# A change to a kernel

A Trainium2 kernel in raw Bass. Each change is traced through the code before it is run; then its result is given, and at the end why.

## The inputs

From the reference program:

~~~python
D_MODEL = 2048
BATCH = 1
SEQ = 256
DEPTH = 1
DILATED_GROUPS = ((128, 1), (512, 4), (2048, 16))
N_ATTN_GROUPS = len(DILATED_GROUPS)
HEADS_PER_GROUP = 4
HEAD_DIM = 128
N_ATTN_HEADS = N_ATTN_GROUPS * HEADS_PER_GROUP
QKV_W = N_ATTN_HEADS * HEAD_DIM
ATTN_OUT = HEADS_PER_GROUP * HEAD_DIM
REL_BUCKETS = 32
REL_MAX_DIST = 2048
D_INNER = 2 * D_MODEL
SSM_HEAD_DIM = 64
SSM_HEADS = D_INNER // SSM_HEAD_DIM
SSM_GROUPS = 8
HEADS_PER_SSM_GROUP = SSM_HEADS // SSM_GROUPS
D_STATE = 128
CONV_K = 4
CHUNK = 128
CONV_DIM = D_INNER + 2 * SSM_GROUPS * D_STATE
D_FF = ((8 * D_MODEL // 3 + 255) // 256) * 256
SPLITS = (QKV_W, QKV_W, QKV_W, D_INNER, CONV_DIM, SSM_HEADS, D_MODEL, D_MODEL)
N_IN = sum(SPLITS)
EPS = 1e-6
BRANCH_WIDTH = D_MODEL // 2
N_BRANCH = 3
PLE_DIM = 256
NORM_EPS = 1e-6
LRU_BLOCK = 64
LRU_BLOCKS = BRANCH_WIDTH // LRU_BLOCK
CONV_WIDTH = 4
LRU_C = 8.0
NSA_HEADS = BRANCH_WIDTH // HEAD_DIM
NSA_KV_HEADS = 2
CMP_BLOCK = 32
CMP_STRIDE = 16
def setup_inputs(seed=0):
    out = dict(first_inputs(seed))
    for name, value in second_inputs(seed + 1).items():
        if name != "x":
            out[name + "_2"] = value
    return out
def setup_inputs(seed=0):
    import zlib
    import numpy as np
    out = dict(_drawn_inputs(seed))
    spreads = {}
    factors = {'b_mod': 3.621,
     'conv_b': 8.0,
     'd_skip': 4.404,
     'ssm_norm_w': 3.161,
     'conv_b_2': 2.744,
     'lru_ba_2': 52.161,
     'lru_bx_2': 22.084,
     'cmp_pos_2': 8.0,
     'nsa_q_gain_2': 8.0,
     'nsa_k_gain_2': 8.0,
     'fox_q_gain_2': 8.0,
     'fox_k_gain_2': 8.0}
    for name, (base, spread) in spreads.items():
        noise = np.random.default_rng([zlib.crc32(name.encode()), seed]).standard_normal(out[name].shape)
        drawn = base * np.exp(spread * noise) if base else spread * noise
        out[name] = jnp.asarray(drawn.astype(out[name].dtype))
    for name, factor in factors.items():
        out[name] = (out[name] * factor).astype(out[name].dtype)
    return out
~~~

## The kernel

This version passes the check below. Parts that the changes do not touch are left out, as marked.

~~~python
from contextlib import ExitStack
import numpy as np
import concourse.bass as bass
from concourse import mybir
F32 = mybir.dt.float32
F32R = mybir.dt.float32r
ALU = mybir.AluOpType
ACT = mybir.ActivationFunctionType
AX = mybir.AxisListType
P = 128
S = 256
D = 2048
# ... lines 13 to 36 left out
CST = [
    ("c", 16), ("bmod", 96), ("n1", 16), ("n2", 16), ("fin", 16), ("cw", 48 * 4), ("cb", 48),
    ("dtb", 1), ("alog", 1), ("dsk", 32), ("ssmn", 32), ("rel", 12),
# ... lines 40 to 55 left out
def first_and_second_block(nc, w16, w11, wm, cst_d, onehot, xt, pt, wab, cw2, out):
    ctx = ExitStack()
    with ctx:
        BASE = 16512
        CSTB = BASE + 98304
        W = CSTB + 9216
        def sb(name, shape, offset, dt=F32):
            return nc.alloc_sbuf_tensor_at(name, shape, dt, offset=offset)
        def sem(name):
            return ctx.enter_context(nc.semaphore(name))
        raw = sb("raw", [P, 4, 16, P], BASE)
        wlo = sb("wlo", [P, 4, 16, P], BASE, F32R)
        whi = sb("whi", [P, 4, 16, P], BASE + 32768, F32R)
        act2 = sb("act2", [P, DT, 2, S], BASE + 65536, F32R)
# ... lines 70 to 73 left out
        dtn = sb("dtn", [P, 2, 64], CSTB + 6272)
        acn = sb("acn", [P, 2, 64], CSTB + 6784)
        decn = sb("decn", [P, 64], CSTB + 7296)
        gain1 = sb("gain1", [P, DT], CSTB + 7552)
        gain2 = sb("gain2", [P, DT], CSTB + 7616)
        mx = sb("mx", [P, 2, 4], CSTB + 7680)
        nmx = sb("nmx", [P, 2, 4], CSTB + 7712)
        sums = sb("sums", [P, 2, 4], CSTB + 7744)
        rsum = sb("rsum", [P, 2, 4], CSTB + 7776)
        cact = sb("cact", [P, 16], CSTB + 7808)
        aneg = sb("aneg", [P, 1], CSTB + 7872)
        nudge = sb("nudge", [P, 8], CSTB + 7904)
        spl = sb("spl", [P, 8], CSTB + 7936)
        rstd = sb("rstd", [P, S], CSTB + 8192)
        def C(name, a=0, n=1):
            return cst[:, CO[name] + a:CO[name] + a + n]
        def Cd(name, a):
            return cst[:, CO[name] + a:CO[name] + a + 1]
        ident = C("ident", 0, 128)
        xT = sb("xT", [P, DT, S], W)
        sqT = sb("sqT", [P, 4, S], W + 16384)
        mraw_a = sb("mraw_a", [P, 4, 4, 512], W + 36864)
        mraw_b = sb("mraw_b", [P, 4, 4, 512], W + 57344)
        mraw_w = sb("mraw_w", [P, 2, 4, 512], W)
        mraw_c = sb("mraw_c", [P, 2, 4, 512], W + 73728)
        macc = sb("macc", [P, 512], W + 98304)
        macp = sb("macp", [P, 512], W + 100352)
        mraw_s = sb("mraw_s", [P, 1, 4, 512], W + 32768)
        macs = sb("macs", [P, 512], W + 45056)
        cz = sb("cz", [P, 16, 32], W + 69632)
        e0T = sb("e0T", [P, DT, S], W + 73728)
        mraw_x = sb("mraw_x", [P, 2, 4, 512], W + 20480)
        sqX = sb("sqX", [P, DT, S], BASE + 65536)
        p_in = sb("p_in", [P, 2, S], W + 90112)
        p2 = sb("p2", [P, 2, 2, S], W + 92160, F32R)
        p_hi, p_lo = p2[:, :, 0, :], p2[:, :, 1, :]
        qkv = sb("qkv", [P, 36, S], W)
        vnat = sb("vnat", [P, 2, 12, P], W + 36864)
        att2 = sb("att2", [P, 4, 2, S], W + 49152, F32R)
        att_hi, att_lo = att2[:, :, 0, :], att2[:, :, 1, :]
        dtr = sb("dtr", [64, S], W + 57344)
        dts = sb("dts", [64, 6, S], W + 58368)
        biasT = sb("biasT", [P, 2, 3, S], W + 75776)
        lgt = sb("lgt", [P, 2, 4, S], W + 81920)
        pT = sb("pT", [P, 2, 8, P], W + 90112)
# ... lines 119 to 126 stand in the diff
        Z = W + 57344
        ub = sb("ub", [P, 2, 259], Z)
        cv = sb("cv", [P, 2, S], Z + 2080)
        bct = sb("bct", [P, 2, 2, S], Z + 4128)
        xs = sb("xs", [P, 2, 4, S], Z + 8224)
        sz = sb("sz", [P, 4, S], Z + 16416)
        acb = sb("acb", [P, 8, 2, P], Z + 20512)
        dec = sb("dec", [P, 8, 2, P], Z + 28704)
        xdt = sb("xdt", [P, 2, 512], Z + 36896)
        xdd = sb("xdd", [P, 512], Z + 40992)
        st0 = sb("st0", [P, 512], Z + 43040)
        cbm = sb("cbm", [P, 2, P], Z + 45088)
        bnat = sb("bnat", [P, P], Z + 46112)
        accA = sb("accA", [P, DT, S], W + 16384)
        mg2 = sb("mg2", [P, DT, 2, S], W + 59392, F32R)
        mg_hi, mg_lo = mg2[:, :, 0, :], mg2[:, :, 1, :]
        tm = sb("tm", [P, 4, S], W + 92160)
        t2 = sb("t2", [P, 2, S], W + 96256)
        x1 = sb("x1", [P, DT, S], W + 32768)
        SW = S + 2
        uh2 = [sb(f"uh2_{n}", [P, 8, SW], W + o, F32R) for n, o in enumerate((16512, 0))]
        ul2 = [sb(f"ul2_{n}", [P, 8, S], W + o, F32R) for n, o in enumerate((49152, 8256))]
        xq = sb("xq", [P, 3, S], W + 24768)
        sqw = sb("sqw", [P, 2, S], W + 27840)
        nx = sb("nx", [P, 8, S], W + 59392)
        hid2 = sb("hid2", [P, FF_T, 2, S], W, F32R)
        hid_hi, hid_lo = hid2[:, :, 0, :], hid2[:, :, 1, :]
        tf = sb("tf", [P, 4, S], W + 90112)
        hf = sb("hf", [P, 2, S], W + 94208)
        xr = sb("xr", [P, 4, S], W + 98304)
        ssum = sb("ssum", [P, 2, S], W + 96256)
        x2T = sb("x2T", [P, DT, S], W + 49152)
        root3 = sb("root3", [P, S], W + 12288)
        accM = sb("accM", [P, DT, S], W + 16384)
        yb2 = sb("yb2", [P, 8, 2, S], W + 32768, F32R)
        yb_hi, yb_lo = yb2[:, :, 0, :], yb2[:, :, 1, :]
        R2 = W + 49152
        stat = sb("stat", [P, 6, S], R2)
        tm2 = sb("tm2", [P, 4, S], W + 98304)
        t3 = sb("t3", [P, 2, S], W + 102400)
        uc = sb("uc", [P, 8, S], R2 + 20480)
        gl = sb("gl", [P, 8, S], W + 16384)
        lw = sb("lw", [P, 4, S], R2 + 32768)
        LT = [sb(f"lt{i}", [P, 4, S], o) for i, o in enumerate((W + 8192, R2 + 28672))]
        LR, LI = ([sb(f"{n}{i}", [P, 4, S], W + o + (24576 if i else 0)) for i in range(2)] for n, o in (("lr", 0), ("li", 4096)))
# ... lines 172 to 203 left out
        pw = ctx.enter_context(nc.psum_tensor("pw", [P, 6, 512], F32))
# ... lines 205 to 209 left out
        br_d = nc.dram_tensor("br_d", [4, 3 * 512], F32, kind="Internal").ap()
        bw_d = nc.dram_tensor("bw_d", [4, P, 3 * 512], F32, kind="Internal").ap()
# ... lines 212 to 225 left out
        quarter = sem("quarter")
        quarter_hi = sem("quarter_hi")
# ... lines 228 to 239 left out
        brow_mm, brow_ev, brow_st = sem("brow_mm"), sem("brow_ev"), sem("brow_st")
        oneh_in = sem("oneh_in")
# ... lines 242 to 406 left out
        def _(pe):
# ... lines 408 to 466 left out
                for q in range(4):
                    pe.wait_ge(quarter_lo, 4 * n + q + 1)
                    for i in range(3):
                        if q == 0:
                            pe.wait_ge(lo_done, c + i + 1)
                        for k in range(4 * q, 4 * q + 4):
                            wh, wl = whi[:, (c + i) % 4, k, :], wlo[:, (c + i) % 4, k, :]
                            acc = acc_of(e + i)
                            pe.matmul(acc, wh, act_hi[:, k, :], start=k == 0 and i < 2, stop=False, skip_group_check=True)
                            pe.matmul(acc, wh, act_lo[:, k, :], start=False, stop=False, skip_group_check=True)
                            mm = pe.matmul(acc, wl, act_hi[:, k, :], start=False, stop=k == 15, skip_group_check=True)
                        if q == 3:
                            mm.then_inc(used, 2)
            def mod_block(n):
                pe.wait_ge(macc_ok, n + 1)
                if n >= 8:
                    pe.wait_ge(mod_ok, n)
                sums = mod_sums(n)
                for j in range(4):
                    mm = pe.matmul(sums[:, j:j + 1], MACC[n][:, j * P:(j + 1) * P], ones[:, 0:1], start=True, stop=True)
                mm.then_inc(mod_mm, 1)
            def mod_rows(n, j):
                if j == 0 and n >= 2:
                    pe.wait_ge(mod_ok, n - 1)
                pe.wait_ge(*mod_landed(4 * n + j))
                for k in range(4):
                    mm = pe.matmul(MBANK[n % 2][32 * k:32 * k + 32, :], cz[:, 4 * j + k, :], mod_slot(4 * n + j)[:, k, :],
                                   start=j == 0, stop=j == 3)
                mm.then_inc(mod_used, 1)
            def rms_summed(n, cols, src=ssum[:, :, :].rearrange("p a n -> p (a n)")):
                pe.wait_ge(rq, n)
                pe.matmul(pw[:, 4, 0:cols], ones[:, :], src[:, 0:cols], start=True, stop=True).then_inc(rm, 1)
            def halves(c, e, rhs, kts, ms=1, hs=range(2), last=1):
                pe.wait_ge(lo_done, c + 1)
                for h in hs:
                    n = 8 // kts // ms
                    for r in range(n):
                        eh = e + (h * n + r)
                        if eh >= 2:
                            pe.wait_ge(*out_of(eh - 1))
                        for m in range(ms):
                            for k in range(kts):
                                kk = 8 * h + (r * ms + m) * kts + k
                                x2 = rhs(k)
                                acc = accp[:, eh % 2, m * S:(m + 1) * S]
                                mm = product(acc, whi[:, c % 4, kk, :], wlo[:, c % 4, kk, :], x2, k == 0, k == kts - 1, False)
# ... lines 513 to 518 stand in the diff
            for j in range(4):
                mod_rows(0, j)
            embed = lambda h: halves(C0["ple"] + 1, E0["ple"] + 4, lambda k: p2[:, k], 2, ms=2, hs=(h,), last=3)
            embed(0)
            mod_block(0)
# ... lines 524 to 529 stand in the diff
                    quarters(10)
                    quarters(11)
                    continue
                n = 2 * q + 2
                if q == 0:
                    embed(1)
                for j in range(4):
                    mod_rows(n, j)
                if q == 0:
                    pe.wait_ge(*out_of(8))
                quarters(3 * q + 1)
                mod_block(n)
                for j in range(4):
                    mod_rows(n + 1, j)
                mod_block(n + 1)
                if q == 0:
                    pe.wait_ge(rv, 1)
                quarters(3 * q + 2)
            for c in range(C0["qkv"], C0["gs"]):
                e = E0["qkv"] + c - C0["qkv"]
                chunk(c, e, acts, after={E0["qkv"]: E0["qs"] + 6, E0["qkv"] + 1: E0["qs"] + 8}.get(e))
# ... lines 551 to 561 stand in the diff
            for n in range(6):
                if n >= 2:
                    pe.wait_ge(tp_ev, n - 1)
                for m in range(2):
                    for t in range(2):
                        mm = pe.transpose(pw[:, 4 + n % 2, (2 * m + t) * P:(2 * m + t + 1) * P],
                                          qkv[:, 24 + 2 * n + m, t * P:(t + 1) * P], ident)
                mm.then_inc(tp_mm, 1)
# ... lines 570 to 578 stand in the diff
                    mm = pe.matmul(flat[:, g * S:g * S + nk], qkv[:, 4 * g + j, q * P:(q + 1) * P],
                                   qkv[:, 12 + 4 * g + j, 0:nk], start=True, stop=True)
                mm.then_inc(aL, 1)
            def turn(u):
                j, q = UNITS[u]
                pe.wait_ge(aB, u + 1)
                if u:
                    pe.wait_ge(aC, u)
                flat = pw[:, 2:4, :].rearrange("p b n -> p (b n)")
                for g in range(3):
                    for t in range(q + 1):
                        mm = pe.transpose(flat[:, (2 * g + t) * P:(2 * g + t + 1) * P],
                                          lgt[:, u % 2, g, t * P:(t + 1) * P], ident)
                mm.then_inc(aT, 1)
            def values(u):
                j, q = UNITS[u]
                pe.wait_ge(aC, u + 1)
                if u:
                    pe.wait_ge(aF, u)
                else:
                    pe.wait_ge(tp_ev, 6)
                n = 0
                for g in range(3):
                    for t in range(q + 1):
                        n += 1
                        mm = pe.matmul(pw[:, 4, 0:P], vnat[:, t, 4 * g + j, :], pT[:, u % 2, 2 * g + t, :],
                                       start=n == 1, stop=n == 3 * (q + 1))
                mm.then_inc(aO, 1)
            gs_chunk(1)
            logits(0)
            gs_chunk(2)
            for u in range(8):
                if u + 1 < 8:
                    logits(u + 1)
                for c in GS[u][1:]:
                    gs_chunk(c - 1)
                if u:
                    values(u - 1)
                gs_chunk(GS[u][-1])
                turn(u)
            values(7)
            pe.wait_ge(dt_ex, 1)
            pe.wait_ge(aA, 8)
            for t in range(2):
                pe.transpose(pw[:, 0, 64 * t:64 * t + 64], dts[:, 0, t * P:(t + 1) * P], ident[0:64, 0:64])
                pe.transpose(pw[:, 0, 128 + 64 * t:192 + 64 * t], dts[:, 1, t * P:(t + 1) * P], ident[0:64, 0:64])
# ... lines 625 to 835 left out
            def att_logits(b):
# ... lines 837 to 843 left out
                for r in range(4):
# ... lines 845 to 850 left out
                    if kind == 3:
                        mm = pe.matmul(o, nudge[:, h:h + 1].to_broadcast([P, P]), zf[:, 0:n], start=False, stop=True)
# ... lines 853 to 913 left out
                    head_sum(6 + c // 2)
                if c >= 18 and c % 2 == 0:
                    pe.wait_ge(*out_of(E0["fx"] + c))
                    transposes([fx[:, c - 2, :], fx[:, c - 1, :]], c // 2 - 1)
            attention(NSA_B, len(BATCH), "b")
            for n in range(16, 24):
                branch_chunk("b", n)
            for c in range(8):
                chunk(C0["fg"] + c, E0["fg"] + c, acts)
            for n in range(24):
                branch_chunk("c", n)
            merged2 = lambda k: m2_2[:, k]
            pe.wait_ge(m2_ok, 1)
            sixteen("w2", merged2, late(merged2, 15, acts_ok, 8), {8: lambda: rms_summed(4, S, sqF[:, 0, :])})
            pe.wait_ge(h_ok, 1)
            sixteen("pg", acts, late(acts, 15, h_ok, 2))
        @block.scalar
        def _(act):
            def hi(c):
                if c >= CHUNKS:
                    return
                act.wait_ge(raw_in[c % 4], c // 4 * 16 + 16)
                if c >= 4:
                    act.wait_ge(used, 2 * (c - 4) + 2)
                k = KFO if C0["fo"] <= c < C0["lx"] else 16
                act.activation(whi[:, c % 4, 0:k, :], raw[:, c % 4, 0:k, :], ACT.Copy).then_inc(hi_done, 1)
            def split_hi(c):
                hi(c + 1)
            def take(c, e, out, func=ACT.Copy, n=S, rows=P, **kw):
                act.wait_ge(used, 2 * (c + SHARED[e]) + 2)
                bank, half = REGION[e]
                act.activation(out, accp[0:rows, bank, half * S:half * S + n], func, **kw).then_inc(evac, 1)
            def root(n, o, v):
                act.wait_ge(rv, n)
                act.activation(o, v, ACT.Sqrt).then_inc(rs, 1)
            LN = {"n": 0}
            def inverse_root(o, v, t, scale=1.0, bias=None):
                kw = {} if bias is None else {"bias": bias}
                LN["n"] += 1
                act.activation(t, v, ACT.Ln, scale=scale, **kw).then_inc(ln_ok, 1)
                return LN["n"], lambda: act.activation(o, t, ACT.Exp, scale=-0.5)
            def log_root(n, o, v, t):
                act.wait_ge(rv, n)
                count, finish = inverse_root(o, v, t)
                act.wait_ge(ln_ok, count)
# ... lines 959 to 964 stand in the diff
            act.wait_ge(x_in, 16)
            act.activation(sqX[:, 8:16, :], xT[:, 8:16, :], ACT.Square).then_inc(e_sq, 1)
# ... lines 967 to 972 stand in the diff
                act.activation(act_hi[:, t, :], src[:, t, :] if src is not nx else nx[:, wide(n % 2, 4), :], ACT.Copy).then_inc(quarter_hi, 1)
            def mod_copy(n):
                act.wait_ge(mod_used, 4 * n + 4)
                if n >= 2:
                    act.wait_ge(mod_mm, n - 1)
                act.activation(MACC[n][:, :], MBANK[n % 2], ACT.Copy).then_inc(macc_ok, 1)
            hi(1)
            def embed_take(c, h):
                act.wait_ge(used, 2 * (C0["ple"] + c) + h + 1)
                for r in range(2):
                    m = 8 * c + 4 * h + 2 * r
                    act.activation(e0T[:, m:m + 2, :], accp[:, r, :].rearrange("p (m n) -> p m n", m=2), ACT.Copy).then_inc(evac, 1)
            embed_take(0, 0)
            embed_take(0, 1)
            root(1, rstd[:, :], sqT[:, 0, :])
            mod_copy(0)
            hi(C0["qs"])
            embed_take(1, 0)
            mod_copy(1)
            for q in range(4):
                c = C0["qs"] + 3 * q
                hi_quarter(q, xT)
                hi(c + 1)
                if q == 0:
                    embed_take(1, 1)
                hi(c + 2)
                if q < 3:
                    mod_copy(2 * q + 2)
                    hi(c + 3)
                    mod_copy(2 * q + 3)
# ... lines 1003 to 1008 stand in the diff
                for i in range(4 * g, 4 * g + 4):
                    act.activation(qkv[:, i, :], QACC[i], ACT.Copy).then_inc(evac, 1)
                if g == 0:
                    hi(C0["qkv"] + 1)
            for c in range(C0["qkv"], C0["dt"]):
# ... lines 1014 to 1030 stand in the diff
                split_hi(C0["gs"] + c + 1)
                take(C0["gs"] + c, E0["gs"] + c, gsb[:, c % 8, :], ACT.Sigmoid)
                if c % 4 == 3:
                    n = c // 4
                    act.wait_ge(*out_of(E0["gs"] + c + 1))
                    if n:
                        act.wait_ge(gs_st, 16 * n)
# ... lines 1038 to 1046 stand in the diff
                               pw[:, 4 + n % 2, :].rearrange("p (m t d) -> p m t d", m=2, t=2),
                               ACT.Copy).then_inc(tp_ev, 1)
            def bias(u):
                j, q = UNITS[u]
                nk = P * (q + 1)
                src = bass.AP(tensor=bw_d.tensor, offset=bw_d.offset + j * P * 1536 + 255 - P * q,
                              ap=[[1535, P], [512, 3], [1, nk]])
                act.dma_start(biasT[:, u % 2, :, 0:nk], src).then_inc(bias_in[u % 2], 16)
            gs_take(1)
            act.wait_ge(brow_st, 80)
            bias(0)
            gs_take(2)
            act.wait_ge(ac_ok, 1)
            act.activation(dts[:, 2, 0:P], dts[:, 2, 0:P], ACT.Exp).then_inc(dt_ex, 1)
            act.dma_start(ac_d.rearrange("g (r n) -> (g r) n", r=8), dts[:, 1, :]).then_inc(ac_st, 16)
            for u in range(8):
                if u + 1 < 8:
                    if u:
                        act.wait_ge(aA, u)
                    bias(u + 1)
                j, q = UNITS[u]
                act.wait_ge(aA, u + 1)
                act.activation(lgt[:, u % 2, 0:3, 0:P * (q + 1)], lgt[:, u % 2, 0:3, 0:P * (q + 1)], ACT.Exp,
                               bias=nmx[:, u % 2, 0:1], accum_out=sums[:, u % 2, 0:1]).then_inc(aX, 1)
                for c in GS[u]:
                    gs_take(c)
                act.wait_ge(aT, u + 1)
                if u >= 2:
                    act.wait_ge(aO, u - 1)
                flat = pw[:, 2:4, :].rearrange("p b n -> p (b n)")
                act.activation(pT[:, u % 2, 0:6, :].rearrange("p (g t) n -> p g t n", t=2)[:, :, 0:q + 1, :],
                               flat[:, 0:768].rearrange("p (g t n) -> p g t n", g=3, t=2)[:, :, 0:q + 1, :],
                               ACT.Copy).then_inc(aC, 1)
            act.wait_ge(gs_st, 64)
            act.wait_ge(ac_st, 16)
            def group(i, h, gg):
                g = 4 * h + gg + 2 * i
                ph = f"ssm{h}"
                act.wait_ge(y_ev, 4 * g + 1)
                act.dma_start(acb[:, :, :, :].rearrange("p r t n -> p (r t n)"),
                              ac_d[one(g), :].to_broadcast([P, 2048])).then_inc(acb_in, 16)
                for j in range(10):
                    c, e = C0[ph] + 10 * gg + j + 20 * i, E0[ph] + 10 * gg + j + 20 * i
                    if j or g % 4 == 0:
                        split_hi(c + 1)
                    if 1 <= j <= 6:
# ... lines 1093 to 1102 left out
                    if j == 2 and g % 4:
                        act.wait_ge(y_sc, deferred(g - 1))
                        act.activation(y_hi[:, wide((g - 1) % 4, 4), :], sz[:, :, :], ACT.Copy).then_inc(y_h, 1)
# ... lines 1106 to 1108 left out
                    if j == 9:
                        act.wait_ge(s0_mm, g + 1)
                        act.activation(st0[:, :], pw[:, 2, :], ACT.Copy).then_inc(s0_ev, 1)
# ... lines 1112 to 1141 left out
            for c in range(4):
                split_hi(C0["ap"] + c + 1)
                for h in range(2):
                    act.wait_ge(used, 2 * (C0["ap"] + c) + h + 1)
                    act.activation(accA[:, 4 * c + 2 * h:4 * c + 2 * h + 2, :],
                                   accp[:, (E0["ap"] + 2 * c + h) % 2, :].rearrange("p (m n) -> p m n", m=2),
                                   ACT.Copy).then_inc(evac, 1)
# ... lines 1149 to 1169 left out
            def unnormed(j):
                act.wait_ge(*out_of(E0["wo"] + j + 1))
                act.activation(sqw[:, j % 2, :], x1[:, j, :], ACT.Square)
                act.activation(uh2[j // 8][:, j % 8, 0:S], x1[:, j, :], ACT.Copy, scale=gain2[:, one(j)]).then_inc(u_hi, 1)
# ... lines 1174 to 1200 left out
            def out_tile(n):
                act.wait_ge(*out_of(E0["fo"] + n + 1))
                act.activation(act_hi[:, n, :], xr[:, n % 4, :], ACT.Copy, scale=lcon[:, n // 8, n % 8:n % 8 + 1]).then_inc(u_hi, 1)
# ... lines 1204 to 1227 left out
            def branch_take(ph, n):
                split_hi(C0["br" + ph] + n + 1)
                if n % 3 < 2:
# ... lines 1231 to 1237 left out
                    take(C0["br" + ph] + n, E0["br" + ph] + n // 3 * 4 + n % 3, tm2[:, m % 4, :], ACT.Sigmoid,
                         bias=C("b2", B2["mg" + ph] + m))
            def gate_take(ph, t):
# ... lines 1241 to 1246 left out
                take(C0[ph] + t, E0[ph] + t, tm2[:, t % 4, :], ACT.Silu, bias=C("b2", B2[ph] + t))
# ... lines 1248 to 1256 left out
            for j in range(8):
# ... lines 1258 to 1261 left out
                take(c, e, gl[:, j, :], ACT.Silu, bias=C("b2", B2["lg"] + j))
                if j % 4 == 2:
# ... lines 1264 to 1266 left out
                    for t in range(4):
                        ins = act.activation(la[:, t, :], lr[:, t, :], ACT.Exp, scale=lcon[:, 4, 4 * i + t:4 * i + t + 1])
                    ins.then_inc(lru_e, 1)
                if j % 4 == 1:
# ... lines 1271 to 1273 left out
                    for t in range(4):
                        act.activation(lr[:, t, :], pw[:, t, 0:S], ACT.Sigmoid, bias=C("ba", 4 * i + t))
                        ins = act.activation(li[:, t, :], pw[:, t, S:2 * S], ACT.Sigmoid, bias=C("bx", 4 * i + t))
                    ins.then_inc(lru_g, 1)
# ... lines 1278 to 1281 left out
            take(c, e, zf[:, :], ACT.Identity, bias=C("b2", B2["bf"]))
# ... lines 1283 to 1298 left out
            for c in range(20):
# ... lines 1300 to 1307 left out
                take(C0["nq"] + c, E0["nq"] + c, nk[:, c, :], ACT.Identity, bias=C("b2", B2["nq"] + c))
# ... lines 1309 to 1315 left out
            act.activation(hc[:, :, :, :].rearrange("p x m n -> p (x m n)"), pw[:, 4, 0:120], ACT.Copy).then_inc(hct_ev, 1)
            branch_take("a", 0)
            def copy_out(n, dst):
                act.wait_ge(tp_mm, n + 1)
                act.activation(dst.rearrange("p t m d -> p m t d"),
                               pw[:, 2 + n % 2, :].rearrange("p (m t d) -> p m t d", m=2, t=2), ACT.Copy).then_inc(tp_ev, 1)
            act.wait_ge(kc_mm, 1)
            act.activation(kcT[:, :], pw[:, 0, 0:30], ACT.Copy)
            act.activation(kcs[:, 0, :], pw[:, 0, 0:30], ACT.Square).then_inc(hq, 1)
            act.activation(vcn[:, :, :].rearrange("p a n -> p (a n)"), pw[0:15, 1, 0:256], ACT.Copy).then_inc(kc_ev, 1)
# ... lines 1326 to 1329 left out
            def attention(b0, b1, ph):
                for b in range(b0, b1):
# ... lines 1332 to 1335 left out
                    for r in range(4):
                        kw = {"accum_out": sums[:, b % 2, r:r + 1]} if kind else {}
                        ins = act.activation(l[:, r, 0:n], l[:, r, 0:n], ACT.Exp, bias=nmx[:, b % 2, r:r + 1], **kw)
                    ins.then_inc(aX, 1)
# ... lines 1340 to 1346 left out
                    act.activation(pt[0:rows, :, 0:k, :],
                                   pw[0:rows, 2:4, :].rearrange("p b (r t n) -> p (b r) t n", r=2, t=2)[:, :, 0:k, :],
                                   ACT.Copy).then_inc(aC, 1)
# ... lines 1350 to 1357 left out
            for c in range(25):
# ... lines 1359 to 1367 left out
                if c < 24:
                    take(C0["fx"] + c, E0["fx"] + c, fx[:, c, :], ACT.Identity, bias=C("b2", B2["fx"] + c))
# ... lines 1370 to 1393 left out
        def _(dve):
# ... lines 1395 to 1436 left out
            def mod_piece(m):
# ... lines 1438 to 1441 left out
                for k in range(4):
                    a = 4 * j + k
                    if a == 0:
                        ins = dve.tensor_scalar(acc[:, :], src[:, 0, :], cact[:, 0:1], None, ALU.mult)
                    else:
                        ins = dve.scalar_tensor_tensor(acc[:, :], src[:, k, :], cact[:, a:a + 1], acc[:, :], ALU.mult, ALU.add)
                    if k < 3:
                        dve.drain()
                ins.then_inc(mod_used, 1)
# ... lines 1451 to 1454 left out
            def mod_finish(n):
                dve.wait_ge(mod_mm, n + 1)
                b = MORDER[n]
                dve.tensor_tensor(modT[:, 4 * b:4 * b + 4], mod_sums(n)[:, 0:4], C("bmod", 4 * b, 4), ALU.add).then_inc(mod_ok, 1)
# ... lines 1459 to 1498 left out
            def modulate(m, src, gain, norm, sh, sc):
# ... lines 1500 to 1503 left out
                for k in range(4 * m, 4 * m + 4):
                    ins = dve.tensor_scalar(src[:, k, :], src[:, k, :], gain[:, k:k + 1], modT[:, sh + k:sh + k + 1],
                                            ALU.mult, ALU.add)
                ins.then_inc(quarter, 1)
# ... lines 1508 to 1521 left out
            lo(1)
            rms_root(1, pw[:, 4, 0:S], sqT[:, 1, :], D, sems=((rm, 1), rv, (rs, 1), sqT[:, 2, :], sqT[:, 0, :]))
            for m in range(4):
                dve.tensor_tensor(xT[:, 4 * m:4 * m + 4, :], xT[:, 4 * m:4 * m + 4, :],
                                  rstd[:, :].rearrange("p (a n) -> p a n", a=1).to_broadcast([P, 4, S]), ALU.mult)
            for q in range(4):
                c = C0["qs"] + 3 * q
                mod_finish(2 * q)
                lo(c)
                mod_finish(2 * q + 1)
                modulate(q, xT, gain1, C("n1", 0, 16), 0, 16)
                low_quarter(q, xT)
                if q == 3:
                    dve.drain().then_inc(acts_ok, 1)
                lo(c + 1)
                lo(c + 2)
            lo(C0["qkv"])
            lo(C0["qkv"] + 1)
            for c in range(C0["qkv"], C0["dt"]):
                split_lo(c + 1)
                ride(c)
                e = E0["qkv"] + c - C0["qkv"]
                add(c, e, qkv[:, 12 + c - C0["qkv"], :])
            split_lo(C0["gs"])
            dve.wait_ge(used, 2 * C0["dt"] + 2)
            dve.tensor_reduce(dtr[:, :], accp[0:64, 0, :].rearrange("p (a n) -> p n a", a=2), AX.X, ALU.add).then_inc(summed, 1)
            dve.drain()
            dve.tensor_scalar(dtr[:, :], dtr[:, :], C("dtb")[0:64, :], None, ALU.add)
            dve.drain()
            dve.wait_ge(*out_of(E0["gs"]))
            softplus(dtr[:, :], [dts[:, k, :] for k in (1, 2, 3, 4)], dts[:, 0, :], 2)
            split_lo(C0["gs"] + 1)
            dve.tensor_scalar(aneg[0:64, :], aneg[0:64, :], -1.0, None, ALU.mult)
            dve.drain()
            dve.tensor_scalar(dts[:, 3, :], dts[:, 0, :], aneg[0:64, 0:1], None, ALU.mult)
            dve.memset(dts[:, 4, :], 1.0)
            dve.drain()
            for t in range(2):
                dve.tensor_tensor_scan(dts[:, 1, t * P:(t + 1) * P], dts[:, 4, 0:P], dts[:, 3, t * P:(t + 1) * P],
                                       0.0, ALU.mult, ALU.add)
            dve.drain()
            dve.tensor_scalar(dts[:, 2, 0:P], dts[:, 1, 0:P], dts[:, 1, P - 1:P], -1.0, ALU.subtract, ALU.mult).then_inc(ac_ok, 1)
            def biased(u):
                j, q = UNITS[u]
                nk = P * (q + 1)
                dve.wait_ge(aL, u + 1)
# ... lines 1568 to 1575 stand in the diff
                dve.drain()
                dve.tensor_reduce(mx[:, u % 2, 0:1], l, AX.XY, ALU.max)
                dve.drain()
                dve.tensor_scalar(nmx[:, u % 2, 0:1], mx[:, u % 2, 0:1], -1.0, None, ALU.mult).then_inc(aA, 1)
            def moved(u):
                j, q = UNITS[u]
                dve.wait_ge(aO, u + 1)
                dve.tensor_copy(ovec[:, u % 2, :], pw[:, 4, 0:P]).then_inc(aF, 1)
                dve.drain()
                pair(att_hi[:, j, q * P:(q + 1) * P], att_lo[:, j, q * P:(q + 1) * P], ovec[:, u % 2, :])
            split_lo(C0["gs"] + 2)
            split_lo(C0["gs"] + 3)
            biased(0)
            for u in range(8):
                if u + 1 < 8:
                    biased(u + 1)
                j, q = UNITS[u]
                l = lgt[:, u % 2, 0:3, 0:P * (q + 1)]
                dve.wait_ge(aX, u + 1)
                dve.reciprocal(rsum[:, u % 2, 0:1], sums[:, u % 2, 0:1])
                dve.drain()
                dve.tensor_scalar(l, l, rsum[:, u % 2, 0:1], None, ALU.mult).then_inc(aB, 1)
                for c in GS[u][1:]:
                    split_lo(C0["gs"] + c)
                if u:
                    moved(u - 1)
                split_lo(C0["gs"] + GS[u][-1] + 1)
            moved(7)
            dve.wait_ge(dt_mm, 1)
            dve.tensor_copy(dtn[:, :, :].rearrange("p t h -> p (t h)"), pw[:, 0, 0:128])
            dve.tensor_copy(acn[:, :, :].rearrange("p t h -> p (t h)"), pw[:, 0, 128:256])
            dve.wait_ge(ac_st, 16)
            dve.tensor_copy(decn[:, :], pw[:, 0, 256:320]).then_inc(dt_ev, 1)
            for n in range(2):
                dve.memset(ub[:, n, 0:3], 0.0).then_inc(conv_d, 1)
            dve.drain()
            def norm_sums(g):
                v = xdd[:, 0:S]
                dve.wait_ge(ssq_mm, 4 * g + 4)
                dve.tensor_scalar(v, pw[:, 5, 0:S], 1.0 / 512, EPS, ALU.mult, ALU.add)
                dve.drain()
                dve.reciprocal(st0[:, 0:S], v).then_inc(ssq_v, 1)
            def norm_scale(g):
                dve.wait_ge(ssq_r, g + 1)
                newton(rstd[:, :], xdd[:, 0:S], xdd[:, S:2 * S])
                for t in range(4):
                    ins = dve.scalar_tensor_tensor(sz[:, t, :], sz[:, t, :], Cd("ssmn", 4 * g + t), rstd[:, :],
                                                   ALU.mult, ALU.mult)
                return ins
            def group(i, h, gg):
# ... lines 1626 to 1629 left out
                def convolve(j):
# ... lines 1631 to 1636 left out
                    for k in range(1, 4):
                        dve.drain()
                        ins = dve.scalar_tensor_tensor(o, u[:, k:k + S], Cd("cw", tile * 4 + k), o, ALU.mult, ALU.add)
                    ins.then_inc(conv_d, 1)
                def stepped(t):
                    dve.wait_ge(xt_mm, 4 * g + t + 1)
                    dve.tensor_tensor(xdt[:, :, t * P:(t + 1) * P].rearrange("p c (r n) -> p c r n", r=2),
                                      pw[:, XT[t], 0:S].rearrange("p (c r n) -> p c r n", c=2, r=2),
                                      dtn[:, :, span(gv * 8 + 2 * t, 2)].rearrange("p c (r a) -> p c r a", a=1).to_broadcast([P, 2, 2, 64]), ALU.mult).then_inc(xt_ev, 1)
                for j in range(10):
# ... lines 1647 to 1660 left out
                    if j == 3:
                        dve.wait_ge(cb_mm, g + 1)
                        dve.tensor_tensor(cbm[:, :, :], pw[:, 0, 0:S].rearrange("p (t n) -> p t n", t=2),
                                          C("tri01", 0, 128).rearrange("p (a n) -> p a n", a=1).to_broadcast([P, 2, P]), ALU.mult)
                        dve.tensor_copy(bnat[:, :], pw[:, 0, 256:384]).then_inc(cb_ev, 1)
                        dve.drain()
                    if j == 4:
                        dve.wait_ge(dec_ex, 2 * g + 1)
                        dve.tensor_tensor(dec[:, :, :, :].rearrange("p r t n -> p r (t n)"), dec[:, :, :, :].rearrange("p r t n -> p r (t n)"),
                                          cbm[:, :, :].rearrange("p t n -> p (t n)").rearrange("p (a n) -> p a n", a=1).to_broadcast([P, 8, S]),
                                          ALU.mult).then_inc(m_ok, 1)
                    if j == 5:
                        dve.wait_ge(dec_ex, 2 * g + 2)
                        dve.tensor_tensor(acb[:, :, 1, :], acb[:, :, 1, :],
                                          bc[:, 1, P:S].rearrange("p (a n) -> p a n", a=1).to_broadcast([P, 8, P]),
# ... lines 1676 to 1678 left out
                    if j == 8:
                        dve.drain()
                        dve.tensor_tensor(xdd[:, :].rearrange("p (r n) -> p r n", r=8),
                                          xdt[:, 0, :].rearrange("p (r n) -> p r n", r=8),
                                          decn[:, wide(gv, 8)].rearrange("p (r a) -> p r a", a=1).to_broadcast([P, 8, 64]),
# ... lines 1684 to 1718 left out
            dve.tensor_scalar(lcon[:, 0, :], C("lam", 0, 8), -1.0, None, ALU.mult)
# ... lines 1720 to 1734 left out
            for j in range(16):
# ... lines 1736 to 1741 left out
                if j:
                    ins = gate_a(j - 1)
            ins.then_inc(mg_ok, 1)
            gate_a(15)
            dve.drain().then_inc(acts_ok, 1)
            def scale_shift(h, t):
                dve.scalar_tensor_tensor(gain2[:, t], modT[:, 64 + t.start:64 + t.stop], 1.0, C("n2", t.start, t.stop - t.start), ALU.add, ALU.mult)
# ... lines 1749 to 1787 left out
            wide_rstd = rstd[:, :].rearrange("p (a n) -> p a n", a=1).to_broadcast([P, 4, S])
            def normed_fi(m):
# ... lines 1790 to 1792 left out
                for k in range(4):
                    a = 4 * m + k
                    ins = dve.tensor_scalar(nx[:, t.start + k, :], nx[:, t.start + k, :], gain2[:, one(a)], modT[:, 48 + a:49 + a],
                                            ALU.mult, ALU.add)
                ins.then_inc(quarter, 1)
# ... lines 1798 to 1831 left out
            for j in range(2 * FF_T):
# ... lines 1833 to 1844 left out
                if j % 2:
                    ins = hidden(j // 2)
                    if j == 2 * FF_T - 3:
                        ins.then_inc(hid_ok, 1)
            dve.drain().then_inc(acts_ok, 1)
            dve.memset(ssum[:, :, :], 0.0)
            dve.tensor_tensor(lcon[:, 0:2, :].rearrange("p a k -> p (a k)"), C("fin", 0, 16), C("ln2", 0, 16), ALU.mult)
# ... lines 1852 to 1886 left out
            ins = dve.memset(ub2[:, :, 0:3], 0.0)
# ... lines 1888 to 1926 left out
            def conv2(t):
                u, o = ub2[:, t % 4:t % 4 + 1, :], uc[:, one(t), :]
                dve.tensor_scalar(o, u[:, :, 0:S], Cd("cw2", t * 4), Cd("cb2", t), ALU.mult, ALU.add)
                for k in range(1, 4):
                    dve.drain()
                    ins = dve.scalar_tensor_tensor(o, u[:, :, k:k + S], Cd("cw2", t * 4 + k), o, ALU.mult, ALU.add)
                ins.then_inc(post, 1)
# ... lines 1934 to 1943 left out
            for i in range(2):
# ... lines 1945 to 1963 left out
                for t in range(4):
# ... lines 1965 to 1968 left out
                    ins = pair(yb_hi[:, 4 * i + t, :], yb_lo[:, 4 * i + t, :], g)
                ins.then_inc(lru_y, 1)
# ... lines 1971 to 1973 left out
            def branch_post(ph, n):
                split_lo(C0["br" + ph] + n + 1)
                if n % 3 == 2:
                    for h in range(2):
# ... lines 1978 to 1986 left out
                        if ph == "c":
                            dve.drain()
                            ins = pair(m2_hi[:, m, :], m2_lo[:, m, :], o)
                            if m == 14:
                                ins.then_inc(m2_ok, 1)
# ... lines 1992 to 1994 left out
            dve.tensor_scalar(C("gnq"), C("gnq"), ATT_SCALE, None, ALU.mult)
            dve.tensor_scalar(C("gfq"), C("gfq"), ATT_SCALE, None, ALU.mult)
            dve.drain()
            def head_norm(n, tiles, gain):
                dve.wait_ge(hr, n + 1)
                newton(hr_[:, :], hv_[:, :], ht_[:, :])
                ins = dve.scalar_tensor_tensor(tiles, tiles, gain, hr_[:, :], ALU.mult, ALU.mult)
                dve.drain().then_inc(hn_ok, 1)
            def block_tokens():
                for x in range(2):
                    for v in range(2):
                        src = nk[:, 8 + 2 * x + v, :].rearrange("p (c t) -> p t c", t=16)
                        for r in range(2):
                            dve.tensor_tensor(kp[:, x, 16 * r:16 * r + 16, 15 * v:15 * v + 15], src[:, :, r:r + 15],
                                              C("pos", 32 * x + 16 * r, 16).rearrange("p (t a) -> p t a", a=1).to_broadcast([P, 16, 15]),
# ... lines 2010 to 2013 left out
            for c in range(2, 20):
                split_lo(C0["nq"] + c + 1)
                if c - 3 in NSA_N:
                    n = NSA_N.index(c - 3)
                    head_norm(n, two(nk, c - 3), C("gnq") if n < 4 else C("gnk"))
# ... lines 2019 to 2035 left out
            dve.scalar_tensor_tensor(kcT[:, :], kcT[:, :], C("gnk"), kcs[:, 1, :], ALU.mult, ALU.mult)
            dve.drain().then_inc(hn_ok, 1)
            branch_post("a", 1)
            def att_bias(b):
# ... lines 2040 to 2046 left out
                mask = (C("tri", 0, 256) if q else C("tri", 128, 128)) if kind else C("cmask", 15 * q, 15)
# ... lines 2048 to 2050 left out
                else:
                    dve.tensor_tensor(l, flat, mask.rearrange("p (a n) -> p a n", a=1).to_broadcast([P, 4, n]), ALU.add)
# ... lines 2053 to 2056 left out
            def att_scale(b):
# ... lines 2058 to 2062 left out
                if kind == 0:
                    dve.tensor_tensor(l, l, C("cmask", 30 + 15 * q, 15).rearrange("p (a n) -> p a n", a=1).to_broadcast([P, 4, 15]), ALU.mult)
# ... lines 2065 to 2074 left out
                for r in range(4):
                    ins = dve.tensor_scalar(l[:, r, :], l[:, r, :], r_[:, r:r + 1], None, ALU.mult)
                ins.then_inc(aB, 1)
# ... lines 2078 to 2119 left out
            for c in range(24):
# ... lines 2121 to 2124 left out
                if 3 <= c < 19 and c % 2:
                    n = (c - 3) // 2
                    head_norm(7 + n, two(fx, 2 * n), C("gfq") if n < 4 else C("gfk"))
# ... lines 2128 to 2133 left out
            for n in range(24):
# ... lines 2135 to 2137 left out
                if n % 3 == 2:
                    for k in range(n // 3 * 2, n // 3 * 2 + 2):
                        dve.scalar_tensor_tensor(x2T[:, k, :], x2T[:, k, :], C("fin", k), root3[:, :], ALU.mult, ALU.mult)
            dve.drain().then_inc(acts_ok, 1)
            for j in range(16):
# ... lines 2143 to 2156 left out
                ins = pair(act_hi[:, j, :], act_lo[:, j, :], x2T[:, j, :])
                if j >= 14:
                    ins.then_inc(h_ok, 1)
            def finish(m):
                o = t3[:, m % 2, :]
                dve.scalar_tensor_tensor(o, eT[:, m, :], C("pleg", m), rstd[:, :], ALU.mult, ALU.mult)
# ... lines 2163 to 2199 left out
def pack(a):
# ... lines 2201 to 2261 left out
    put("rel", np.concatenate([f("rel_bias"), np.full((1, 12), NEG, np.float32)]))
# ... lines 2263 to 2289 left out
    return {"w16": w16, "w11": w11, "wm": wm, "cst": cst, "onehot": distance_buckets(),
            "xt": feature_major(f("x")[0]), "pt": feature_major(f("p_2")[0, 0]), "wab": wab, "cw2": cw2}
_NAMES = ["w16", "w11", "wm", "cst", "onehot", "xt", "pt", "wab", "cw2"]
# ... lines 2293 to 2305 left out
~~~

## The check

Each version is built for the chip and then run in the instruction-level simulator with its race detector on. The run must end, and the outputs must be finite and agree with the reference within bounds. A version can fail by a data race, a semaphore race, a deadlock, NaN or inf, wrong values, a read of memory that it has not written, or a refusal by the build. The simulator fills memory that was never written with NaN and refuses most reads of bytes that still belong to an earlier tile.

## Change 1, to the kernel above

~~~diff
--- before.py
+++ after.py
@@ -119,8 +119,8 @@
         ovec = sb("ovec", [P, 2, P], W + 64512)
         gsb = sb("gsb", [P, 8, S], W + 65536)
         gsr = sb("gsr", [P, 8, S], W + 49152)
-        brow = sb("brow", [4, 3, 512], W + 98304)
-        oneh = sb("oneh", [33, 3, 512], W + 81920)
+        brow = sb("brow", [4, 3, 512], BASE + 81920)
+        oneh = sb("oneh", [33, 3, 512], BASE + 88064)
         y2 = sb("y2", [P, 16, 2, S], W, F32R)
         y_hi, y_lo = y2[:, :, 0, :], y2[:, :, 1, :]
         accS = sb("accS", [P, DT, S], W + 32768)
@@ -513,6 +513,10 @@
                     mm.then_inc(used, last if h else 1)
             pe.wait_ge(ones_ok, 1)
             pe.wait_ge(cz_ok, 1)
+            pe.wait_ge(oneh_in, 16)
+            for g in range(3):
+                mm = pe.matmul(pw[0:4, 1 + g, :], C("rel", 4 * g, 4)[0:33, :], oneh[0:33, g, :], start=True, stop=True)
+            mm.then_inc(brow_mm, 1)
             pe.wait_ge(p_ok, 1)
             halves(C0["ple"], E0["ple"], lambda k: p2[:, k], 2, ms=2)
             rms_summed(1, S, sqX[:, 0, :])
@@ -524,6 +528,7 @@
             for j in range(4):
                 mod_rows(1, j)
             mod_block(1)
+            pe.wait_ge(brow_ev, 1)
             for q in range(4):
                 quarters(3 * q)
                 if q == 3:
@@ -551,11 +556,7 @@
                 if c in MSUM:
                     mod_block(MSUM[c])
             pe.wait_ge(*out_of(E0["qs"] + 12))
-            pe.wait_ge(oneh_in, 16)
             pe.wait_ge(mod_ok, 13)
-            for g in range(3):
-                mm = pe.matmul(pw[0:4, g, :], C("rel", 4 * g, 4)[0:33, :], oneh[0:33, g, :], start=True, stop=True)
-            mm.then_inc(brow_mm, 1)
             def gs_chunk(c):
                 chunk(C0["gs"] + c, E0["gs"] + c, acts)
             gs_chunk(0)
@@ -570,9 +571,7 @@
             def logits(u):
                 j, q = UNITS[u]
                 nk = P * (q + 1)
-                if u == 0:
-                    pe.wait_ge(brow_ev, 1)
-                else:
+                if u:
                     pe.wait_ge(aA, u)
                 flat = pw[:, 0:2, :].rearrange("p b n -> p (b n)")
                 for g in range(3):
@@ -959,6 +958,7 @@
                 finish().then_inc(rs, 1)
             def warm_root():
                 act.activation(spl[:, 0:1], ones[:, 0:1], ACT.Ln)
+            act.dma_start(oneh[:, :, :], onehot).then_inc(oneh_in, 16)
             act.wait_ge(cst_in, 16)
             act.activation(cact[:, :], C("c", 0, 16), ACT.Silu).then_inc(cact_ok, 1)
             hi(0)
@@ -967,6 +967,12 @@
             for n in range(2):
                 act.activation(nudge[:, n:n + 1], C("c", n, 1), ACT.Copy).then_inc(silu_d, 1)
             act.activation(nudge[:, 2:3], C("c"), ACT.Copy).then_inc(s0_ev, 1)
+            act.wait_ge(brow_mm, 1)
+            for g in range(3):
+                ins = act.activation(brow[:, g, :], pw[0:4, 1 + g, :], ACT.Copy)
+            ins.then_inc(brow_ev, 1)
+            act.wait_ge(brow_ev, 1)
+            act.dma_start(br_d, brow[:, :, :].rearrange("j g n -> j (g n)")).then_inc(brow_st, 16)
             def hi_quarter(n, src):
                 act.wait_ge(quarter, n + 1)
                 t = slice(4 * (n % 4), 4 * (n % 4) + 4)
@@ -1003,6 +1009,9 @@
                 else:
                     act.wait_ge(*out_of(8))
                     act.dma_start(e_d, e0T[:, :, :].rearrange("p k n -> p (k n)")).then_inc(e_st, 16)
+            act.wait_ge(brow_st, 16)
+            for j in range(4):
+                act.dma_start(bw_d[j], br_d[j:j + 1, :].to_broadcast([P, 1536])).then_inc(brow_st, 16)
             hi(C0["qkv"])
             for g in range(3):
                 act.wait_ge(used, 2 * (C0["qs"] + 9 + g) + 2)
@@ -1014,17 +1023,10 @@
                 split_hi(c + 1)
             act.wait_ge(e_st, 16)
             act.wait_ge(mod_ok, 13)
-            act.dma_start(oneh[:, :, :], onehot).then_inc(oneh_in, 16)
             split_hi(C0["dt"] + 1)
             act.wait_ge(spx, 1)
             act.activation(dts[:, 2, :], dts[:, 1, :], ACT.Exp, scale=-1.0).then_inc(spe, 1)
             act.activation(aneg[0:64, :], C("alog")[0:64, :], ACT.Exp).then_inc(spe, 1)
-            act.wait_ge(brow_mm, 1)
-            for g in range(3):
-                ins = act.activation(brow[:, g, :], pw[0:4, g, :], ACT.Copy)
-            ins.then_inc(brow_ev, 1)
-            act.wait_ge(brow_ev, 1)
-            act.dma_start(br_d, brow[:, :, :].rearrange("j g n -> j (g n)")).then_inc(brow_st, 16)
             def gs_take(c):
                 if c % 4 == 0 and c >= 8:
                     act.wait_ge(gs_st, 16 * (c // 4 - 1))
@@ -1038,9 +1040,6 @@
                     act.dma_start(gs_d[:, n * 4 * S:(n + 1) * 4 * S],
                                   gsb[:, n % 2 * 4:n % 2 * 4 + 4, :].rearrange("p k n -> p (k n)")).then_inc(gs_st, 16)
             gs_take(0)
-            act.wait_ge(brow_st, 16)
-            for j in range(4):
-                act.dma_start(bw_d[j], br_d[j:j + 1, :].to_broadcast([P, 1536])).then_inc(brow_st, 16)
             for n in range(6):
                 act.wait_ge(tp_mm, n + 1)
                 act.activation(vnat[:, :, 2 * n:2 * n + 2, :].rearrange("p t m d -> p m t d"),
@@ -1568,8 +1567,6 @@
                 dve.wait_ge(bias_in[u % 2], 16 * (u // 2 + 1))
                 if u >= 2:
                     dve.wait_ge(aT, u - 1)
-                else:
-                    dve.wait_ge(brow_ev, 1)
                 flat = pw[:, 0:2, :].rearrange("p b n -> p (b n)")[:, 0:768].rearrange("p (g n) -> p g n", g=3)[:, :, 0:nk]
                 l = lgt[:, u % 2, 0:3, 0:nk]
                 dve.scalar_tensor_tensor(l, flat, ATT_SCALE, biasT[:, u % 2, :, 0:nk], ALU.mult, ALU.add)
~~~

### Trace

1. The hunks, in order.
 - Addresses: `brow` moves from W + 98304 to BASE + 81920, and `oneh` from W + 81920 to BASE + 88064.
 - PE start: gains `pe.wait_ge(oneh_in, 16)` and three matmuls into `pw[0:4, 1 + g, :]` (banks 1, 2, 3), with `brow_mm` +1.
 - PE before the quarter loop: gains `pe.wait_ge(brow_ev, 1)`.
 - PE before `gs_chunk`: loses the `oneh_in` wait and the matmuls into banks 0 to 2.
 - PE `logits`: loses the `brow_ev` wait for u = 0.
 - ACT start: gains the `oneh` load.
 - ACT after the `nudge` copies: gains the wait on `brow_mm`, three copies to `brow`, `brow_ev`, and the store to `br_d` with `brow_st` +16.
 - ACT after the quarter loop: gains the `brow_st` wait and four stores to `bw_d`.
 - ACT later: loses the old load, copies, store and `bw_d` stores.
 - DVE `biased`: loses the `brow_ev` wait for u below 2.

2. The bytes at the new addresses. `act2` is `[P, DT, 2, S]` at BASE + 65536. With DT = 16 and S = 256 it spans 16 × 2 × 256 × 4 = 32768 bytes, up to BASE + 98304. `sqX` is 16 × 256 × 4 = 16384 bytes and ends at BASE + 81920, where `brow` begins. `brow` is 3 × 512 × 4 = 6144 bytes per partition, [81920, 88064). `oneh` is [88064, 94208). `raw`/`wlo` end at 32768 and `whi` ends at 65536. So the new buffers avoid `sqX` but lie inside `act2`. Each k-tile of `act2` takes 2048 bytes (hi 1024, lo 1024). `brow` covers tiles 8, 9 and 10, and `oneh` covers tiles 11, 12 and 13.

3. Is `oneh` written before it is read? ACT issues `act.dma_start(oneh[:, :, :], onehot).then_inc(oneh_in, 16)` as its first printed item here, and PE waits for 16 before its matmuls. By the Trainium skill's DMA page, the full 16 means that all the data landed. Partitions 0 to 32 are loaded and `oneh[0:33, g, :]` reads exactly those. This closes.

4. Is `C("rel", ...)` loaded when PE reads it? PE has no printed `cst_in` wait at this place. It does wait for `cz_ok`; `cz` appears to be derived from `cact`, and ACT computes `cact` after `act.wait_ge(cst_in, 16)`. The producer of `cz` is in omitted lines, so the chain is plausible and is left there.

5. Do the matmuls collide in PSUM? Output is 512 fp32, one bank each, `start=True, stop=True`. Next, `halves` writes `accp`, whose definition is left out; however `logits` uses `pw[:, 0:2]` while `gs_chunk` works in the accumulators, and `pw` has six banks of eight, so `accp` appears to be the other two. `rms_summed` writes `pw[:, 4, ...]`, outside banks 1 to 3. `mod_rows(0, j)` and `mod_rows(1, j)` write `MBANK`, and `mod_block` writes `mod_sums`; both run before `pe.wait_ge(brow_ev, 1)`. Their banks are in omitted lines, so a collision there cannot be established or excluded. The quarter accumulators come after the `brow_ev` wait, so their first writes follow ACT's three reads.

6. Can the early waits deadlock? ACT waits for `brow_mm` after the `sqX` squares and the `nudge` copies. PE needs `ones_ok`, `cz_ok` and `oneh_in` for it. `oneh_in` comes from ACT's earlier DMA, and `cact_ok` is incremented before the new wait. PE's embedding matmuls come after the `brow` matmuls and need `lo_done`. Nothing that the `brow` matmuls need is shown after ACT's wait. PE's later `brow_ev` wait needs only ACT's copies. No cycle appears.

7. Is `brow` complete before its store reads it? The last copy increments `brow_ev` and ACT waits for 1 before the DMA. ACT's queue is strict FIFO, so the third copy's completion follows the first two. This closes.

8. When are `brow` bytes overwritten? ACT next runs, for q = 0 to 3, `hi_quarter(q, xT)`, whose body is `act.wait_ge(quarter, n + 1)`, `t = slice(4 * (n % 4), 4 * (n % 4) + 4)`, and a copy to `act_hi[:, t, :]`.
 - q = 0: tiles 0 to 3, BASE + 65536 to 73728. Only `sqX` lies there.
 - q = 1: tiles 4 to 7, to BASE + 81920. Still clear of `brow`.
 - q = 2: tiles 8 to 11, from BASE + 81920. Tile 8 hi is [81920, 82944), the first 1024 bytes of `brow` row g = 0. Tiles 9 and 10 hit rows 1 and 2, and tile 11 hits the start of `oneh`.
 - q = 3: tiles 12 to 15, which hit the rest of `oneh`.
 All 128 partitions are written, including the four that the store reads. `act_hi` is defined in omitted lines, but the `act2` shape and sibling pairs such as `att_hi = att2[:, :, 0, :]` give this layout.

9. Is the `oneh` overwrite ordered? ACT has waited for `brow_mm`, incremented on the last matmul. Matmuls complete in program order, so all `oneh` reads are over before q = 2 starts. That half closes.

10. Is the `brow` overwrite ordered after the store to `br_d` has read it? The store is `act.dma_start(br_d, brow[...]).then_inc(brow_st, 16)`. The waits on ACT between it and `hi_quarter(2)` are `used`, `rv`, `mod_used`, `mod_mm`, `raw_in` and `quarter`; none concerns this DMA. The first printed wait on `brow_st` is `act.wait_ge(brow_st, 16)`, placed after the loop, beyond both q = 2 and q = 3. Could DVE or PE carry the ordering through `quarter`? `modulate` increments `quarter` after working on `xT` and `modT`; no printed DVE or PE line waits for `brow_st`. Issuing the DMA on ACT's own queue does not help, because it runs on the DMA engines and none of those waits tells that it is done. The read of `brow` and the ACT write to tiles 8 to 10 are therefore unordered. DVE's `low_quarter(2, xT)` writes the lo halves of those tiles and has the same gap. In practice the DMA probably finishes long before, but nothing enforces that.

11. The remaining places. The `bw_d` stores start after `brow_st` reaches 16, and `bias(0)` waits for 80 = 16 + 4 × 16. One DMA is outstanding at the first wait, so that count is clean. Dropping the `brow_ev` waits in `logits` and `biased` is harmless: PE passed `brow_ev` before the loop, and DVE's `aL` wait inherits it. The old W regions are merely vacated.

12. Weighing. The forecast is a data race on SBUF: the `br_d` store reads `brow` while `hi_quarter(2)` writes the same bytes, with the first `brow_st` wait too late. This holds on every schedule as a missing order. The values would likely survive, so the race detector would be what reports it. The unseen `MBANK` placement could only add a further conflict of the same kind. The remaining doubt is an unseen wait on `brow_st` in omitted lines.

Verdict before the run: it fails with a data race (chance of passing: 10 in 100).

### Result

The version failed with a data race.

~~~text
RaceCondition: Single-core race (core 0)
WRITE(act2_52) without proper synchronization with prior op READ(brow_97) that updates brow_st to 16, but this WRITE only waited on brow_st >= 0. The prior op is SDMA packets on HWDGE queue of Activation (qActDynamicHW) engines 0,1,2,3 (#1 on engine 0).
Prior Instruction I-24510 : ACT DMACopy wait:S[brow_ev]>=1 out=[dt.float32@br_d_set:[[1536, 4], [1, 1536]]] in=[dt.float32@brow_97_set:[[1536, 4], [1, 1536]]] queue=qActDynamicHW mode=Copy oob_is_err=True cce_op=AluOpType.bypass single_packet=False ant_dge_precooked=True  update:S[brow_st]+=16
Current Instruction I-24567 : ACT Activation wait:S[quarter]>=3 out=[dt.float32r@act2_52_set+4096:[[8192, 128], [512, 4], [1, 256]]] in=[dt.float32@xT_70_set+2048:[[4096, 128], [1, 1024]], 0, 1, 0] func=ActivationFunctionType.Copy  update:S[quarter_hi]++1
~~~

## Trying a fix

Step 10 found this fault. The prior READ is the `br_d` store from `brow`; the WRITE, `act2` at offset 4096 with `quarter` >= 3, is `hi_quarter(2, xT)`. The wait for `brow_st` >= 16 must precede that copy; the printed one follows the loop.

~~~diff
--- before.py
+++ after.py
@@ -998,4 +998,6 @@
             for q in range(4):
                 c = C0["qs"] + 3 * q
+                if q == 2:
+                    act.wait_ge(brow_st, 16)
                 hi_quarter(q, xT)
                 hi(c + 1)
~~~

Only the `br_d` store has raised `brow_st` by then, so 16 means that `brow` has been read. The wait depends on nothing that `hi_quarter(2, xT)` produces, so it adds no cycle. DVE's `low_quarter` likely waits for `quarter_hi` and inherits the order. The later `bw_d` increments still follow a wait. A later conflict may have been hidden, above all where old `brow_ev` waits were dropped, but `aL`, `bias_in` and `mod_ok` appear to cover those. Chance of passing: 84 in 100.

The patched version passed the check.

The run confirms that the wait before `hi_quarter(2, xT)` orders the read of `brow` and that no fault that the check can see hid behind it; the patched version was not run on a chip. The patch cures the fault and gives up the overlap of the store with that copy and with what ACT does after it. The wait after the loop is now redundant. That `low_quarter` waits for `quarter_hi` was a guess at left-out lines.

## Why change 1 failed

The rule is that of the DMA page of the Trainium skill: the DMA's full completion count is the ordering, and issuing both the DMA and the later write from ACT does not put the DMA's read before that write. Before the change `brow` lay at W + 98304, outside `act2`, so no quarter copy touched it.

On a chip nothing holds ACT back either, so a late store would put activations into `br_d`. How often that would happen was not tried.

The trace in hindsight. The forecast was right. Step 10 decided it, with step 8's layout, and both hold.

Step 4 (`cz` from `cact`), step 5 (`accp`, `MBANK`) and the `low_quarter` remark in step 10 rested on left-out lines. The message bears out step 8's assumed `act_hi` layout. The patched version passes with the same matmuls, banks and dropped `brow_ev` waits, so in the simulator the doubts of steps 4 and 5 close, and so does the doubt of the try about the dropped waits. It adds no wait on DVE for `low_quarter`, so the low halves needed none of their own.

To carry over. When a buffer that a DMA reads is moved into the span of a larger tensor, find the first later write of each part of that tensor that the buffer covers and check that a wait on the DMA's full completion count comes before it, even on the engine that issued the DMA.
